# A change to a kernel

A Trainium2 kernel in raw Bass. Each change is traced through the code before it is run; then its result is given, and at the end why.

## The inputs

From the reference program:

~~~python
D_MODEL = 1024
BATCH = 1
SEQ = 256
DEPTH = 2
EPS = 1e-6
HEAD_DIM = 64
ROPE_THETA = 10000.0
BLOCK = 128
SWA_HEADS = 8
SWA_KV_HEADS = 2
SWA_WINDOW = BLOCK
DSA_HEADS = 8
DSA_KV_HEADS = 2
IDX_HEADS = 4
IDX_DIM = 64
DSA_TOPK = 256
RET_HEADS = 4
RET_KEY_DIM = 64
RET_VAL_DIM = 128
RET_CHUNK = 128
POOL_WINDOWS = (2, 4, 8, 16)
POOL_GROUP_DIM = 128
N_BRANCH = 4
BRANCH_WIDTH = 512
MEM_LEN = 256
X_HEADS = 4
X_HEAD_DIM = D_MODEL // X_HEADS
D_FF = (7 * D_MODEL) // 2
N_EXPERTS = 8
TOP_K = 2
IN_SIZES = (
    SWA_HEADS * HEAD_DIM, SWA_KV_HEADS * HEAD_DIM, SWA_KV_HEADS * HEAD_DIM,
    DSA_HEADS * HEAD_DIM, DSA_KV_HEADS * HEAD_DIM, DSA_KV_HEADS * HEAD_DIM,
    IDX_HEADS * IDX_DIM, IDX_DIM, IDX_HEADS,
    RET_HEADS * RET_KEY_DIM, RET_HEADS * RET_KEY_DIM, RET_HEADS * RET_VAL_DIM, RET_HEADS * RET_VAL_DIM,
    len(POOL_WINDOWS) * POOL_GROUP_DIM,
    N_BRANCH * D_MODEL,
)
D_IN = sum(IN_SIZES)
kernel_name = "hybrid_gated_parallel_mixer_block"
def setup_inputs(seed: int = 0) -> dict:
    key = jax.random.key(seed)
    ks = jax.random.split(key, 24)
    f32 = jnp.float32
    n_dense = (DEPTH + 1) // 2
    n_moe = DEPTH // 2
    n_pool = len(POOL_WINDOWS)
    xw = X_HEADS * X_HEAD_DIM
    def dense(k, shape, fan_in):
        return jax.random.normal(k, shape, f32) * (fan_in ** -0.5)
    def gain(k, shape, scale=0.02):
        return 1.0 + scale * jax.random.normal(k, shape, f32)
    return {
        "x": jax.random.normal(ks[0], (BATCH, SEQ, D_MODEL), f32),
        "mem": jax.random.normal(ks[1], (BATCH, MEM_LEN, D_MODEL), f32),
        "positions": jnp.arange(SEQ, dtype=jnp.int32)[None, :]
        + jax.random.randint(ks[2], (BATCH, 1), 0, 1024, dtype=jnp.int32),
        "norm_mix": gain(ks[3], (DEPTH, D_MODEL)),
        "w_in": dense(ks[4], (DEPTH, D_MODEL, D_IN), D_MODEL),
        "attn_sink": 0.5 * jax.random.normal(ks[5], (DEPTH, SWA_HEADS), f32),
        "w_branch": dense(ks[6], (DEPTH, N_BRANCH, BRANCH_WIDTH, D_MODEL), BRANCH_WIDTH),
        "w_out": dense(ks[7], (DEPTH, D_MODEL, D_MODEL), D_MODEL),
        "pool_w": dense(ks[8], (DEPTH, n_pool, POOL_GROUP_DIM, POOL_GROUP_DIM), POOL_GROUP_DIM),
        "pool_scale": gain(ks[9], (DEPTH, n_pool * POOL_GROUP_DIM), 0.1),
        "norm_cross": gain(ks[10], (DEPTH, D_MODEL)),
        "norm_mem": gain(ks[11], (DEPTH, D_MODEL)),
        "w_xq": dense(ks[12], (DEPTH, D_MODEL, xw), D_MODEL),
        "w_xkv": dense(ks[13], (DEPTH, D_MODEL, 2 * xw), D_MODEL),
        "w_xo": dense(ks[14], (DEPTH, xw, D_MODEL), xw),
        "norm_ffn": gain(ks[15], (DEPTH, D_MODEL)),
        "dense_w_gu": dense(ks[16], (n_dense, D_MODEL, 2 * D_FF), D_MODEL),
        "dense_w_down": dense(ks[17], (n_dense, D_FF, D_MODEL), D_FF),
        "router_w": dense(ks[18], (n_moe, D_MODEL, N_EXPERTS), D_MODEL),
        "moe_w_gu": dense(ks[19], (n_moe, N_EXPERTS, D_MODEL, 2 * D_FF), D_MODEL),
        "moe_w_down": dense(ks[20], (n_moe, N_EXPERTS, D_FF, D_MODEL), D_FF),
        "norm_final": gain(ks[21], (D_MODEL,)),
    }
def setup_inputs(seed=0):
    import zlib
    import numpy as np
    out = dict(_drawn_inputs(seed))
    spreads = {}
    factors = {'attn_sink': 4.372, 'norm_cross': 2.667, 'norm_final': 2.747}
    for name, (base, spread) in spreads.items():
        noise = np.random.default_rng([zlib.crc32(name.encode()), seed]).standard_normal(out[name].shape)
        drawn = base * np.exp(spread * noise) if base else spread * noise
        out[name] = __import__('jax').numpy.asarray(drawn.astype(out[name].dtype))
    for name, factor in factors.items():
        out[name] = (out[name] * factor).astype(out[name].dtype)
    return out
~~~

## The kernel

This version passes the check below. Parts that the changes do not touch are left out, as marked.

~~~python
import math
from contextlib import ExitStack
import numpy as np
import concourse.bass as bass
from concourse import mybir
F32 = mybir.dt.float32
F32R = mybir.dt.float32r
I32 = mybir.dt.int32
U32 = mybir.dt.uint32
ALU = mybir.AluOpType
ACT = mybir.ActivationFunctionType
AX = mybir.AxisListType
P = 128
EPS = 1e-6
ROPE_THETA = 10000.0
HEAD_DIM = 64
# ... lines 17 to 34 left out
ROUTE_IDS = 6
# ... lines 36 to 43 left out
RING = 36864
UNIT = 512
XUNITS = 2
XW = [2048, 1536]
ROWS = 4
# ... lines 49 to 58 left out
        for half in range(2):
# ... lines 60 to 80 left out
class Signal:
    def __init__(self, sem, steps):
        self.sem, self.steps = sem, list(steps)
    def at(self, turn, step):
        return turn * len(self.steps) + (self.steps.index(step) + 1)
# ... lines 86 to 91 left out
    pieces, freed_by, before, at = [], [], [], 0
# ... lines 93 to 127 left out
def build(nc, x_in, mem_in, positions, norm_mix, w_in, attn_sink, w_branch, w_out, pool_w, pool_scale,
          norm_cross, norm_mem, w_xq, w_xkv, w_xo, norm_ffn, dense_w_gu, dense_w_down, router_w,
          moe_w_gu, moe_w_down, norm_final, out):
    DEPTH, D = norm_mix.shape
    T = x_in.shape[1]
    NT = T // P
    KD = D // P
    E, F = moe_w_down.shape[1], moe_w_down.shape[2]
# ... lines 136 to 141 left out
    JOB = plan_job()
    PIECES, FREED_BY = plan_ring(JOB, E)
# ... lines 144 to 154 left out
    with ctx:
        def sb(name, shape, dt=F32):
            return ctx.enter_context(nc.sbuf_tensor(name, shape, dt))
        def sb_shared(name, shape, low_name, low_shape):
            with nc.sbuf_tensor(name, shape, F32) as plain:
                pass
            return plain, sb(low_name, low_shape, F32R)
        def sem(name):
            return ctx.enter_context(nc.semaphore(name))
        x = sb("x", [P, NT, D])
        tok, tok_low = sb_shared("tok", [P, NT, D], "tok_low", [P, NT * D])
        memT = sb("memT", [P, KD, T])
        with nc.sbuf_tensor("ring", [P, RING], F32) as ring:
# ... lines 168 to 184 left out
        ident = sb("ident", [P, P])
# ... lines 186 to 199 left out
        eps_sb = sb("eps_sb", [P, 1])
        ones, triu, slots_iota = (pool_m1[:, i, :] for i in range(3))
        ss = sb("ss", [P, NT])
        rt = sb("rt", [P, NT])
        rs_mix = sb("rs_mix", [P, NT])
# ... lines 205 to 210 left out
        sm = sb("sm", [P, 8])
# ... lines 212 to 260 left out
        final_gain = got
# ... lines 262 to 264 left out
        gained = flat_heads[:, 0:1024]
# ... lines 266 to 277 left out
        N_MORE = E + ROUTE_IDS
# ... lines 279 to 287 left out
        bank = [ctx.enter_context(nc.psum_tensor(f"bank{i}", [P, 512], F32)) for i in range(8)]
        gate_banks, up_banks = (bank[0:2], bank[2:4], bank[4:6]), (bank[6:8], bank[0:2], bank[2:4])
        down_banks, row_banks, pick_bank = bank[4:6], bank[6:8], bank[0]
        first_gather = [bank[4][:, 0:256], bank[5][:, 0:256], bank[6][:, 0:256], bank[7][:, 256:512]]
        logits, earlier_members = bank[7][:, 0:16], bank[7][:, 64:66]
        placed, members_of = bank[7][:, 80:96], bank[7][:, 96:112]
        def acc(c, t):
            return bank[2 * c.parity + t]
        def small(layer, name):
            return bank[4 + small_bank[layer][name]]
# ... lines 298 to 310 left out
        kv_landed = [sem(f"kv_landed{i}") for i in range(2)]
        up_landed = [sem(f"up_landed{i}") for i in range(2)]
        hi_done = sem("hi_done")
# ... lines 314 to 319 stand in the diff
        bank_free = [Signal(sem(f"bank_free{b}"), [f"{l} {s}" for l in range(DEPTH) for s in SMALL[l] if small_bank[l][s] == b])
                     for b in range(4)]
        acc_free = [Signal(sem(f"acc_free{q}"), [c.name for c in CHUNKS if c.parity == q and c.name not in ("bq", "aq", "rqk")]) for q in range(2)]
# ... lines 323 to 327 left out
        setup_free = sem("setup_free")
        norm_names = ["mix", "cross", "ffn"]
        norm_act = Signal(sem("norm_act"), [f"{n} {s}" for n in norm_names for s in ("sq", "root")])
        norm_dve = Signal(sem("norm_dve"), [f"{n} {s}" for n in norm_names for s in ("sq", "inv")])
# ... lines 332 to 339 stand in the diff
                                        "tB0", "tB1", "mem 0", "mem 2", "mem 4", "mem 6", "m0", "m1", "m2", "m3"]
                        + [f"c{i}" for i in range(4)]
                        + ["xp00", "xp10", "xt0", "xt1", "xp01", "xp11", "xt2", "xt3"] + [f"f{i}" for i in range(4)])
        values_hi = Signal(sem("values_hi"), ["xkv2", "xkv3"])
        mem_split = Signal(sem("mem_split"), ["0", "2", "4", "6"])
        mem_scaled = sem("mem_scaled")
        turned_hi = Signal(sem("turned_hi"), TURNED)
        turned_lo = Signal(sem("turned_lo"), TURNED)
        mem_turned = Signal(sem("mem_turned"), ["w0", "w1", "w2", "w3"])
        ROPE_CHUNKS = ["idx", "bq", "kv", "aq", "rqk"]
        rope_mult = Signal(sem("rope_mult"), [f"{c}{t}" for c in ROPE_CHUNKS for t in range(NT)])
        rope_add = Signal(sem("rope_add"), [f"{c}{t}" for c in ROPE_CHUNKS for t in range(NT)])
        weigh = Signal(sem("weigh"), [f"{t} head{h}" for t in range(NT) for h in range(4)])
        rank = Signal(sem("rank"), [f"{t} {s}" for t in range(NT) for s in
# ... lines 354 to 356 left out
        soft_dve = {g: Signal(sem(f"soft_dve_{g}"), ["max", "sunk", "shift", "sink shift", "total", "inv"]
                              if g[0] == "a" else ["max", "shift", "inv"]) for g in GROUPS}
        soft_normed = sem("soft_normed")
        branch_split = Signal(sem("branch_split"), ["A", "B"])
        soft_act = {g: Signal(sem(f"soft_act_{g}"), ["exp"] + (["sink exp"] if g[0] == "a" else [])) for g in GROUPS}
        ret_act = Signal(sem("ret_act"), ["squares", "root"])
        ret_dve = Signal(sem("ret_dve"), ["inv"])
        up_added = Signal(sem("up_added"), [f"{b}{h}" for b in "CAB" for h in range(2)])
        xsoft_dve = Signal(sem("xsoft_dve"), [f"{s}{i}" for i in range(2) for s in ("max", "shift0", "shift", "inv", "normed")])
        dense_tr = Signal(sem("dense_tr"), ["tr"])
        dense_silu = Signal(sem("dense_silu"), ["silu"])
        dense_hid = Signal(sem("dense_hid"), ["hid"])
        dense_hi = Signal(sem("dense_hi"), ["hi"])
        dense_lo = Signal(sem("dense_lo"), ["lo"])
        dense_acc = Signal(sem("dense_acc"), ["half0", "half1"])
        units = [str(v) for v in range(XUNITS)]
        ffn_silu = Signal(sem("ffn_silu"), [str(g) for g in range(GROUPS_X)])
        ffn_hid = Signal(sem("ffn_hid"), units)
        ffn_tr = Signal(sem("ffn_tr"), units)
# ... lines 376 to 386 left out
        pick_copied = sem("pick_copied")
        tables_ready = sem("tables_ready")
        x_gathered = sem("x_gathered")
        first_gathered_full = sem("first_gathered_full")
# ... lines 391 to 397 stand in the diff
        groups_full = sem("groups_full")
        groups_copied = sem("groups_copied")
        first_rows = sem("first_rows")
# ... lines 401 to 410 left out
            return (b[0] + (b[1] // SLOTS + 1)) * 16
        def expert_pieces(j, o):
            return PIECES[j][o] if isinstance(j, int) and j < E else SPARE_PIECES[o]
# ... lines 414 to 423 stand in the diff
            needs = [number(plus(EXPERTS_BASE, i)) + 1 for i in slots]
            if hi > 2 * half:
                needs.append(chunk_at(DEPTH - 1, "xq3"))
            if hi > 2 * half + 8 * UNIT and lo < 2 * half + 16 * UNIT:
                needs.append(number(plus(EXPERTS_BASE, SLOTS - 1)) + 1)
            return max(needs, default=0)
        def expert_done(j, o):
            return j * len(JOB) + o + 1
        def rows_of(strip):
            return slice(strip * GROUP, (strip + 1) * GROUP)
        G0, U0, D0, D1 = 0, 8, 16, 20
        PICKS_AT = D0 + 1
# ... lines 436 to 448 left out
        def chunk_source(name, i, layer):
# ... lines 450 to 466 left out
            if name in TURNED:
                lo = int(name[-1]) * 256
                return {"k": w_xkv, "q": w_xq}[name[1]][layer, :, lo:lo + 256].rearrange("(k p) n -> p k n", p=P)
            lo = int(name[-1]) * 512
# ... lines 471 to 478 left out
        def expert_source(e, o):
            which, at = JOB[o]
            if which == "d":
                rows = P * ROWS
                return moe_w_down[0, bass.ds(e, 1), at * rows:(at + 1) * rows, :].rearrange("a (p k) n -> p (a k n)", k=ROWS)
            col = "gu".index(which) * F
            return moe_w_gu[0, bass.ds(e, 1), at * P:(at + 1) * P, col:col + F].rearrange("a p n -> p (a n)")
# ... lines 486 to 518 left out
        def _(sp):
            def start(dst, src, landed=inputs_landed):
                sp.dma_start(dst, src).then_inc(landed, 16)
            def load_block(b, src, width=UNIT):
                sp.wait_ge(block_used, number(b) + 1)
                sp.dma_start(raw[:, slot(b), :, 0:width], src).then_inc(raw_landed[slot(b)], 16)
            def load_expert(e, o, j):
                if not isinstance(j, int):
                    if SPARE_FREED_BY[o] is None:
                        sp.wait_ge(expert_used, expert_done(j - 1, len(JOB) - 1))
                    else:
                        sp.wait_ge(expert_used, expert_done(j, SPARE_FREED_BY[o]))
                elif FREED_BY[j][o] is None:
                    needs = opening_needs(o)
                    if needs[0]:
                        sp.wait_ge(block_used, needs[0])
                    if needs[1]:
# ... lines 536 to 541 stand in the diff
                    at += hi - lo
            def opening_needs(o):
                used = max(before_experts(lo, hi) for lo, hi in PIECES[0][o])
                return used, int(max(hi for lo, hi in PIECES[0][o]) > (2 * SLOTS * 4 + 16) * UNIT)
            def load_planned(n):
# ... lines 547 to 553 left out
                elif c.name[:3] in ("upA", "upB"):
                    branch, half = "ABCD".index(c.name[2]), int(c.name[3])
                    rows = w_branch[layer, branch, :, half * 512:(half + 1) * 512].rearrange("(g m d) n -> g d m n", g=2, d=64)
                    sp.wait_ge(block_used, number((0, n)) + 1)
                    sp.dma_start(raw[0:64, n % SLOTS, :, :], rows[0]).then_inc(raw_landed[n % SLOTS], 16)
                    sp.dma_start(raw[64:128, n % SLOTS, :, :], rows[1]).then_inc(up_landed[half], 16)
                elif c.name == "kv":
                    load_block((0, n), chunk_source("kv", i, layer), 256)
                    sp.dma_start(raw[:, n % SLOTS, :, 256:512], chunk_source("kv second", i, layer)).then_inc(kv_landed[i], 16)
                elif c.name in TURNED:
                    sp.wait_ge(block_used, number((0, n)) + 1)
                    sp.dma_start(turned_view(raw, (0, n)), chunk_source(c.name, i, layer)).then_inc(raw_landed[n % SLOTS], 16)
# ... lines 566 to 594 left out
            sp.wait_ge(routed, 1)
# ... lines 596 to 600 left out
            n_more = sp.value_load(route_i[0:1, N_MORE:N_MORE + 1], min_val=0, max_val=ROUTE_IDS)
# ... lines 602 to 606 left out
            sp.wait_ge(x_scaled, n_more + (E - 1))
            sp.nop()
            sp.dma_start(final_gain, norm_final.rearrange("(a d) -> a d", a=1).broadcast_to([P, D])).then_inc(final_landed, 16)
            for half in range(2):
                cols = slice(half * 512, (half + 1) * 512)
                sp.wait_ge(final_rows, 1 + half)
                sp.dma_start(out[0, 0:P, cols], tok[:, 0, cols]).then_inc(stored, 16)
            sp.wait_ge(last_rows, 1)
            sp.dma_start(out[0, P:T, 0:512], tok[:, 1, 0:512]).then_inc(stored, 16)
            sp.wait_ge(stored, 16 * 4)
        @block.gpsimd
        def _(gp):
# ... lines 619 to 631 left out
            for j in range(32):
                inv = np.float32(1.0) / np.float32(ROPE_THETA) ** (np.float32(2 * j) / np.float32(HEAD_DIM))
# ... lines 634 to 718 left out
        def _(act):
            def hi(b, width=UNIT):
# ... lines 721 to 735 left out
            def square_sum(src, junk, own, turn, step):
                act.activation(junk[:, 0, :], src[:, 0, :], ACT.Square, accum_out=ss[:, 0:1]).then_inc(own.sem, 1)
                act.wait_ge(own.sem, own.at(turn, step))
            def root_of_mean(own, other, turn, step):
                act.wait_ge(other.sem, other.at(turn, step))
                act.activation(rt[:, :], ss[:, :], ACT.Sqrt, bias=eps_sb[:, 0:1], scale=1.0 / D).then_inc(own.sem, 1)
# ... lines 742 to 744 left out
            def split_gain(layer, name, dst, kind, q):
                act.wait_ge(small_full.sem, full_at(layer, name))
                for i, k in enumerate((2 * q, 2 * q + 1)):
                    ins = act.activation(dst[:, 0, k, :], small(layer, name)[:, i * T:(i + 1) * T], ACT.Copy,
                                         scale=gain_at(layer, kind, k))
                ins.then_inc(act_hi.sem, 1)
            def split_pool(layer, i):
                act.wait_ge(small_full.sem, full_at(layer, f"pooly{i}"))
                for j in range(2):
                    g = 2 * i + j
                    ins = act.activation(stat1[:, 0, g, :], small(layer, f"pooly{i}")[:, j * T:(j + 1) * T], ACT.Copy,
                                         scale=gains[:, 64 + 4 * layer + g:65 + 4 * layer + g])
# ... lines 757 to 783 left out
            def exps(layer, g):
# ... lines 785 to 787 left out
                for h in range(8):
                    ins = act.activation(scores[:, h, 0:nk], scores[:, h, 0:nk], ACT.Exp, bias=snm[:, h:h + 1],
                                         scale=0.125, accum_out=ssum[:, h:h + 1])
# ... lines 791 to 794 left out
            def relu(layer, name, lo, nk):
                act.wait_ge(small_full.sem, full_at(layer, name))
                (act.activation(relu_sb[:, lo:4:2, 0:nk],
                                       small(layer, name)[:, 0:2 * nk].rearrange("p (h n) -> p h n", h=2), ACT.Relu,
                                       scale=0.125)).then_inc(bank_sem(layer, name), 1)
# ... lines 800 to 804 left out
            def heads_copied(layer, name):
                lo, hi_, by = head_tiles[name]
# ... lines 807 to 816 left out
            def retention_sums(layer):
                for t in range(NT):
                    act.wait_ge(small_full.sem, full_at(layer, f"ro{t}"))
                    for h in range(4):
                        ins = act.activation(o_buf[:, 0, t, h * P:(h + 1) * P], small(layer, f"ro{t}")[:, h * P:(h + 1) * P], ACT.Square,
                                             accum_out=rss[:, t, h:h + 1])
# ... lines 823 to 873 left out
            def work(layer, name, i):
# ... lines 875 to 992 left out
                elif at == ("xo1", 1):
# ... lines 994 to 996 left out
                    else:
# ... lines 998 to 1002 left out
                        act.activation(part_logits[:, :], bank[0][:, 0:T], ACT.Copy).then_inc(groups_copied, 1)
                        root_of_mean(norm_act, norm_dve, layer, "ffn sq")
            def router_rows(name, q):
                act.wait_ge(small_full.sem, full_at(1, name))
                for i, k in enumerate((2 * q, 2 * q + 1)):
                    ins = act.activation(feed_t[:, k, :], small(1, name)[:, i * T:(i + 1) * T], ACT.Copy,
                                         scale=gain_at(1, "ffn", k))
                ins.then_inc(bank_sem(1, name), 1)
            def dense_work(which, u, i):
# ... lines 1012 to 1015 left out
                if which == "g" and i == 1:
                    if u == 0:
                        act.wait_ge(norm_dve.sem, norm_dve.at(0, "ffn inv"))
# ... lines 1019 to 1053 left out
            def expert_job(j, first, last=False):
# ... lines 1055 to 1062 left out
                act.activation(turned_pick, pick_bank[:, :].rearrange("p (b t) -> p b t", b=2), ACT.Copy).then_inc(pick_copied, 1)
                act.wait_ge(expert_used, expert_done(j, len(JOB) - 1))
# ... lines 1065 to 1104 left out
            act.wait_ge(norm_dve.sem, norm_dve.at(1, "ffn inv"))
            act.activation(tok[:, 0, :], x[:, 0, :], ACT.Copy, scale=rs_ffn[:, 0:1])
            act.activation(tok[:, 1, :], x[:, 1, :], ACT.Copy, scale=rs_ffn[:, 1:2]).then_inc(tokens_act, 1)
# ... lines 1108 to 1110 left out
            act.activation(rt_exp, rt_diff, ACT.Exp).then_inc(route_act, 1)
            expert_job(0, True)
            act.wait_ge(routed, 1)
            n_jobs = act.value_load(route_i[0:1, N_MORE:N_MORE + 1], min_val=0, max_val=ROUTE_IDS) + E
# ... lines 1115 to 1129 stand in the diff
            act.wait_ge(last_rows, 2)
            act.dma_start(out[0, P:T, 512:1024], tok[:, 1, 512:1024]).then_inc(stored, 16)
        @block.vector
        def _(dve):
            def lo(b, width=UNIT):
# ... lines 1135 to 1137 left out
            def lo_planned(n):
# ... lines 1139 to 1141 left out
                lo((0, n), UNIT if layer == "dense" else c.n)
            def square_sum(src, junk, own):
                dve.scalar_tensor_tensor(out=junk[:, 1, :], in0=src[:, 1, :], scalar=1.0, in1=src[:, 1, :],
                                                op0=ALU.mult, op1=ALU.mult, accum_out=ss[:, 1:2]).then_inc(own.sem, 1)
# ... lines 1146 to 1148 left out
            def scale_of_sums(rs, own, other, turn, pre):
                dve.wait_ge(other.sem, other.at(turn, f"{pre}root"))
                dve.reciprocal(rs[:, :], rt[:, :]).then_inc(own.sem, 1)
                dve.wait_ge(own.sem, own.at(turn, f"{pre}inv"))
# ... lines 1153 to 1192 left out
            def split_rows(layer, name, k0, t):
                dve.wait_ge(act_hi.sem, act_hi.at(layer, name))
                cols = slice(t * P, (t + 1) * P)
                (dve.tensor_tensor(stat1[:, 1, k0:k0 + 4, cols],
                                          small(layer, name)[:, :].rearrange("p (k n) -> p k n", k=4),
                                          f32_of(stat1[:, 0, k0:k0 + 4, cols]), ALU.subtract)).then_inc(bank_sem(layer, name), 1)
            def split_branch(layer, letter, k0):
                for t in range(NT):
                    cols = slice(t * P, (t + 1) * P)
# ... lines 1202 to 1219 left out
            def rotate(layer, name):
# ... lines 1221 to 1225 left out
                for t in range(NT):
                    if n:
                        dve.wait_ge(rope_add.sem, rope_add.at(layer, f"{ROPE_CHUNKS[n - 1]}{t}"))
                    src, scale = acc(c, t), rs_mix[:, t:t + 1]
# ... lines 1230 to 1284 left out
            def soft_start(layer, g):
                t, sig = int(g[1]), soft_dve[g]
                nk, banks = P * (t + 1), 2 * (t + 1)
# ... lines 1288 to 1310 left out
                if g[0] == "a":
# ... lines 1312 to 1316 left out
                    dve.tensor_scalar(snm[:, :], sm[:, :], -1.0, None, ALU.mult).then_inc(sig.sem, 1)
                    dve.tensor_tensor(sds[:, :], sink_sb[:, layer, :], sm[:, :], ALU.subtract).then_inc(sig.sem, 1)
                else:
                    dve.tensor_scalar(snm[:, :], smx[:, :], -0.125, None, ALU.mult).then_inc(sig.sem, 1)
            def soft_end(layer, g):
# ... lines 1322 to 1328 left out
                dve.reciprocal(sinv[:, :], ssum[:, :]).then_inc(sig.sem, 1)
                dve.wait_ge(sig.sem, sig.at(layer, "inv"))
# ... lines 1331 to 1348 left out
            def retention_normed(layer):
                dve.wait_ge(ret_act.sem, ret_act.at(layer, "root"))
                dve.reciprocal(rrs[:, :, :], rrt[:, :, :]).then_inc(ret_dve.sem, 1)
                dve.wait_ge(ret_dve.sem, ret_dve.at(layer, "inv"))
                dve.wait_ge(acc_free[CH["rg"].parity].sem, acc_free[CH["rg"].parity].at(layer, "rg"))
                for t in range(NT):
                    for h in range(4):
                        cols = slice(h * P, (h + 1) * P)
# ... lines 1357 to 1360 left out
            def gated(layer, name, between=None):
                branch, half, c = name[2], int(name[3]), CH[name]
                cols = slice(half * 512, (half + 1) * 512)
# ... lines 1364 to 1374 left out
            def residual(layer, name):
# ... lines 1376 to 1378 left out
                for t in range(NT):
# ... lines 1380 to 1383 left out
                    xs = x[:, t, half * 512:(half + 1) * 512]
# ... lines 1385 to 1390 left out
            def cross_start(layer, i):
# ... lines 1392 to 1397 left out
                for t in range(NT):
                    cols = slice(4 * t + 2 * i, 4 * t + 2 * i + 2)
# ... lines 1400 to 1436 left out
            def work_of(layer, name, i):
# ... lines 1438 to 1446 left out
                elif at == ("bq", 0):
                    if layer == 0:
                        dve.wait_ge(mem_landed, 16)
                        scale_of_rows(tok, mem_junk, rs_mem, mem_dve, mem_act, 0, "")
                        for t in range(NT):
                            dve.tensor_scalar(tok[:, t, :], tok[:, t, :], rs_mem[:, t:t + 1], None, ALU.mult).then_inc(mem_scaled, 1)
# ... lines 1453 to 1568 left out
                elif at == ("xo0", 1):
                    residual(layer, "xo0")
                    if layer:
                        dve.wait_ge(acc_free[CH["xo0"].parity].sem, acc_free[CH["xo0"].parity].at(layer, "xo0"))
                        dve.tensor_reduce(group_sum, ident[:, :].rearrange("p (g e) -> p e g", g=4)[:, 0:8, :], AX.X, ALU.add)
                        dve.memset(bank[0][:, 0:T], 0.0).then_inc(groups_zeroed, 1)
# ... lines 1575 to 1591 left out
            def hidden_split(u, first):
                dve.wait_ge(dense_hi.sem, dense_hi.at(u, "hi"))
                for t in range(NT):
                    cols = slice(t * P, (t + 1) * P)
# ... lines 1596 to 1598 left out
            def dense_work(which, u, i):
# ... lines 1600 to 1615 left out
                if which == "d":
# ... lines 1617 to 1622 left out
                    for t in range(NT):
                        xs = x[:, t, i * 512:(i + 1) * 512]
                        ins = dve.tensor_tensor(xs, xs, bank[4 + 2 * i + t][:, :], ALU.add)
                    ins.then_inc(dense_acc.sem, 1)
            def expert_hidden(j, v, first):
# ... lines 1628 to 1632 left out
                else:
                    dve.wait_ge(expert_used, expert_done(j, D0 - 1))
# ... lines 1635 to 1659 left out
            def picks(j):
                dve.wait_ge(slots_chosen, j + 1)
                if isinstance(j, int):
# ... lines 1663 to 1668 left out
            def scattered(j):
                for i in range(2 * NT):
                    t, half = i // 2, i % 2
                    xs = x[:, t, half * 512:(half + 1) * 512]
                    dve.wait_ge(scatter_full, j * (2 * NT) + (i + 1))
                    dve.tensor_tensor(xs, xs, row_banks[half][:, :], ALU.add).then_inc(scatter_added, 1)
            def expert_job(j, first, last=False):
# ... lines 1676 to 1680 left out
                expert_hidden(j, 1, first)
                expert_turned(j, 1)
                if not last:
# ... lines 1684 to 1693 stand in the diff
                return rt_area[:, at:at + NT * n].rearrange("p (t e) -> p t e", t=NT)
            top, idx, idx_f = of_tokens(16), of_tokens(32), of_tokens(48)
            first_member, first_place, first_slot = (rt_area[:, a:a + NT] for a in (0, 2, 4))
# ... lines 1697 to 1701 left out
            order_of, numbers = ids[:, 0:E], slots_iota[:, 0:E]
# ... lines 1703 to 1821 left out
            dve.tensor_copy(gains[:, 0:16], bank[0][:, 0:16]).then_inc(setup_free, 1)
# ... lines 1823 to 1858 left out
            expert_job(0, True)
            dve.wait_ge(routed, 1)
            n_jobs = dve.value_load(route_i[0:1, N_MORE:N_MORE + 1], min_val=0, max_val=ROUTE_IDS) + E
# ... lines 1862 to 1882 stand in the diff
            def product(dst, stationary, k, cols, b, low, kt, n, start, stop):
                x_hi, x_lo = stationary[:, 0, k, cols], stationary[:, 1, k, cols]
                wh, wl = w_hi[:, slot(b), kt, 0:n], low[:, kt, 0:n]
                pe.matmul(dst, x_hi, wh, start=start, stop=False)
                pe.matmul(dst, x_hi, wl, start=False, stop=False)
                return pe.matmul(dst, x_lo, wh, start=False, stop=stop)
            def consume(b, stationary, k0, dsts, n, first, last, low=in_place_lo, between=None, signal_rows=False):
# ... lines 1890 to 1892 left out
                for t, dst in enumerate(dsts):
                    if t and between is not None:
                        between()
                    for kt in range(4):
                        if opening and t == 0:
                            opening_piece(kt)
                        ins = product(dst[:, 0:n], stationary, k0 + kt, slice(t * P, (t + 1) * P), b, low(b), kt, n,
# ... lines 1900 to 1927 left out
            def scores_of(layer, g):
                t, q0, kt_ = int(g[1]), (5 if g[0] == "a" else 0), (4 if g[0] == "a" else 9)
                nk, banks = P * (t + 1), 2 * (t + 1)
# ... lines 1931 to 1977 left out
            def pooled(layer):
# ... lines 1979 to 1981 left out
                for i in range(2):
                    b = opened(layer, f"pool{i}")
                    for j in range(2):
                        g, at = 2 * i + j, j * T
                        cols = slice(g * P, (g + 1) * P)
# ... lines 1987 to 2012 left out
            def retention_outs(layer):
                released(layer, "rv")
                for t in range(NT):
                    b = opened(layer, f"ro{t}")
                    for h in range(4):
                        if t == 0:
                            emptied(layer, f"st{h}")
                        cols = slice(h * P, (h + 1) * P)
# ... lines 2021 to 2061 left out
            def last_feed_rows():
                names = ["f2", "f3"]
                banks = [opened(1, name) for name in names]
# ... lines 2065 to 2088 left out
            def after(layer, name, i):
# ... lines 2090 to 2092 left out
                elif at == ("idx", 0) and layer == 0:
                    pe.wait_ge(more_landed, 4 * 16)
                    b = opened(0, "gains")
                    pe.transpose(b[:, 0:56], more_rows, ident[0:56, 0:56]).then_inc(small_full.sem, 1)
# ... lines 2097 to 2215 left out
            def turned_products(layer, c, b, moving):
                pe.wait_ge(lo_done, number(b) + (1 + SLOTS))
                wh, wl = turned_view(w_hi, b), turned_view(low_in_place, b)
                for k0 in (0, 4):
# ... lines 2220 to 2223 left out
                    for j in range(2):
                        cols = slice(j * P, (j + 1) * P)
# ... lines 2226 to 2258 left out
            def dense_unit_block(which, u, i):
                b = dense_block(which, u, i)
                if which == "d":
                    if i == 0:
                        pe.wait_ge(dense_lo.sem, dense_lo.at(u, "lo"))
# ... lines 2264 to 2282 left out
            def up_products(j, o, g, v):
                which, k = JOB[o]
                dst = (gate_banks if which == "g" else up_banks)[g][v]
                b, hi = 4 * v, 4 * v + slab(v) // P
                while b < hi:
# ... lines 2288 to 2290 left out
                    cols = slice((b - 4 * v) * P, (b - 4 * v + n) * P)
# ... lines 2292 to 2308 left out
            def up_blocks_by_half(j, groups):
                for v in range(XUNITS):
                    for o in range(D0 - UP_TAIL, D0):
                        if v == 0:
                            pe.wait_ge(expert_landed[o], expert_in(j, o))
                        for g in range(groups):
# ... lines 2315 to 2317 left out
                        elif o == D0 - 1:
                            ins.then_inc(up_halved, 1)
            def down_products(j, o, groups):
                v, m0 = (0, (o - D0) * ROWS) if o < D1 else (1, (o - D1) * ROWS)
# ... lines 2322 to 2327 stand in the diff
                            ins = pe.matmul(down_banks[0][rows_of(2 * h + a), :], hidden[:, a, m0 + n, :], ring[:, at:at + 512],
                                            start=(opens and n == 0), stop=(ends and n == ROWS - 1))
                    if groups < GROUPS_X or n % 2 == 0:
                        continue
                    for a in range(2):
                        for h in range(2):
                            at = ring_at(j, o, (n - 1 + a) * D + h * 512)
                            ins = pe.matmul(down_banks[1][rows_of(2 * h + a), :], hidden[:, 2, m0 + n - 1 + a, :], ring[:, at:at + 512],
                                            start=(opens and n == 1), stop=(ends and n == ROWS - 1))
                ins.then_inc(expert_used, 1)
            def expert_ready(j, o, first):
                if o == G0 and not first:
                    pe.wait_ge(x_scaled, j)
                    pe.wait_ge(pick_copied, j)
# ... lines 2342 to 2348 left out
                elif o == D0:
                    pe.wait_ge(ffn_tr.sem, ffn_tr.at(j, "0"))
                    if not first:
                        pe.wait_ge(y_copied_act, j)
# ... lines 2353 to 2359 stand in the diff
                        ins = pe.matmul(first_gather[q][:, i * CAP:(i + 1) * CAP], tok[:, t, kt * P:(kt + 1) * P],
                                        pick[:, t, :], start=(t == 0), stop=(t == NT - 1))
                ins.then_inc(first_gathered_full, 1)
            def rows_of_next(j, groups):
                pe.wait_ge(picks_made, j + 1)
                pe.wait_ge(ffn_hid.sem, ffn_hid.at(j, "1"))
                for g in range(groups):
# ... lines 2367 to 2370 left out
                ins.then_inc(rows_full, 1)
                for b in range(2):
                    for t in range(NT):
# ... lines 2374 to 2395 stand in the diff
                        up_blocks_by_half(j, groups)
                    if D0 - UP_TAIL <= o < D0:
                        continue
                    expert_ready(j, o, first)
                    if o < D0:
                        up_block(j, o, groups, first)
                    else:
                        down_products(j, o, groups)
                    if o in SCATTER_AT and not first:
                        t = SCATTER_AT.index(o)
                        if t == 0:
                            outputs_ready(j - 1)
                        else:
                            pe.wait_ge(scatter_added, j * (2 * NT) - 2)
# ... lines 2410 to 2415 stand in the diff
            pe.transpose(bank[0][:, 0:16], gain_rows, ident[0:16, 0:16]).then_inc(setup_full, 1)
            for q in range(2):
                pe.wait_ge(x_landed[q], 16)
# ... lines 2419 to 2439 left out
            groups_of = [GROUPS_X - (JOB_ORDER[j] >= E - LIGHT) for j in range(E)] + [GROUPS_X]
            for j in range(E - 1):
                expert_job(j, j == 0, groups_of[j], groups_of[j - 1], groups_of[j + 1])
            pe.wait_ge(routed, 1)
            n_more = pe.value_load(route_i[0:1, N_MORE:N_MORE + 1], min_val=0, max_val=ROUTE_IDS)
            expert_job(E - 1, False, groups_of[E - 1], groups_of[E - 2], GROUPS_X)
            with pe.If(n_more < 1):
                scatter_last(E - 1, groups_of[E - 1])
# ... lines 2448 to 2453 stand in the diff
        "moe_w_gu", "moe_w_down", "norm_final"]
def kernel(**inputs):
    import numpy as _np
# ... lines 2457 to 2469 left out
~~~

## The check

Each version is built for the chip and then run in the instruction-level simulator with its race detector on. The run must end, and the outputs must be finite and agree with the reference within bounds. A version can fail by a data race, a semaphore race, a deadlock, NaN or inf, wrong values, a read of memory that it has not written, or a refusal by the build. The simulator fills memory that was never written with NaN and refuses most reads of bytes that still belong to an earlier tile.

## Change 1, to the kernel above

~~~diff
--- before.py
+++ after.py
@@ -314,6 +314,7 @@
         lo_done = sem("lo_done")
         block_used = sem("block_used")
         expert_landed = [sem(f"expert_landed{i}") for i in range(len(JOB))]
+        last_row_landed = [sem(f"last_row_landed{n}") for n in range(ROWS)]
         expert_used = sem("expert_used")
         up_halved = sem("up_halved")
         small_full = Signal(sem("small_full"), [f"{l} {s}" for l in range(DEPTH) for s in SMALL[l]])
@@ -332,8 +333,8 @@
         mem_act = Signal(sem("mem_act"), ["sq", "root"])
         mem_dve = Signal(sem("mem_dve"), ["sq", "inv"])
         tokens_act = sem("tokens_act")
-        ends_act = Signal(sem("ends_act"), ["sq0", "root0", "sq1", "root1"])
-        ends_dve = Signal(sem("ends_dve"), ["gained", "inv0", "inv1"])
+        ends_act = Signal(sem("ends_act"), ["sq", "root"])
+        ends_dve = Signal(sem("ends_dve"), ["gained0", "gained1", "sum", "inv"])
         final_rows = sem("final_rows")
         last_rows = sem("last_rows")
         act_hi = Signal(sem("act_hi"), [f"h{i}" for i in range(4)] + ["pooly0", "pooly1", "tC0", "tC1", "tA0", "tA1",
@@ -391,7 +392,6 @@
         scatter_full = sem("scatter_full")
         scatter_added = sem("scatter_added")
         last_full = sem("last_full")
-        last_added = sem("last_added")
         route_full = sem("route_full")
         rows_added = sem("rows_added")
         groups_zeroed = sem("groups_zeroed")
@@ -414,10 +414,16 @@
         def ring_at(j, o, n):
             a, b = expert_pieces(j, o)[0]
             return (a + n) % RING
+        def by_row(j, o):
+            return isinstance(j, int) and (j, o) == (E - 1, len(JOB) - 1)
         def expert_in(j, o):
+            fixed = [0 if by_row(i, o) else len(PIECES[i][o]) for i in range(E)]
             if isinstance(j, int) and j < E:
-                return 16 * sum(len(PIECES[i][o]) for i in range(j + 1))
-            return j * 16 + 16 * (sum(len(PIECES[i][o]) for i in range(E)) - (E - 1))
+                return 16 * sum(fixed[:j + 1])
+            return j * 16 + 16 * (sum(fixed) - (E - 1))
+        def row_pieces(j, o, n):
+            at = ring_at(j, o, n * D)
+            return [(at, at + D, 0)] if at + D <= RING else [(at, RING, 0), (0, at + D - RING, RING - at)]
         def before_experts(lo, hi):
             half = SLOTS * 4 * UNIT
             slots = [i for i in range(SLOTS) for a in (0, half) if a + i * 4 * UNIT < hi and lo < a + (i + 1) * 4 * UNIT]
@@ -536,6 +542,11 @@
                         sp.wait_ge(groups_full, needs[1])
                 else:
                     sp.wait_ge(expert_used, expert_done(*FREED_BY[j][o]))
+                if by_row(j, o):
+                    for n in range(ROWS):
+                        for lo, hi, at in row_pieces(j, o, n):
+                            sp.dma_start(ring[:, lo:hi], expert_source(e, o)[:, n * D + at:n * D + at + hi - lo]).then_inc(last_row_landed[n], 16)
+                    return
                 at = 0
                 for lo, hi in expert_pieces(j, o):
                     sp.dma_start(ring[:, lo:hi], expert_source(e, o)[:, at:at + hi - lo]).then_inc(expert_landed[o], 16)
@@ -1115,15 +1126,17 @@
             with act.Fori(1, n_jobs - 1) as j:
                 expert_job(j, False)
             expert_job(n_jobs - 1, False, True)
-            act.wait_ge(last_added, 2)
-            act.activation(tok[:, 0, :], x[:, 0, :], ACT.Square, accum_out=ss[:, 0:1]).then_inc(ends_act.sem, 1)
-            act.wait_ge(ends_act.sem, ends_act.at(0, "sq0"))
-            act.activation(rt[:, 0:1], ss[:, 0:1], ACT.Sqrt, bias=eps_sb[:, 0:1], scale=1.0 / D).then_inc(ends_act.sem, 1)
-            act.wait_ge(last_added, 4)
-            act.activation(tok[:, 1, :], x[:, 1, :], ACT.Square, accum_out=ss[:, 1:2]).then_inc(ends_act.sem, 1)
-            act.wait_ge(ends_act.sem, ends_act.at(0, "sq1"))
-            act.activation(rt[:, 1:2], ss[:, 1:2], ACT.Sqrt, bias=eps_sb[:, 0:1], scale=1.0 / D).then_inc(ends_act.sem, 1)
-            act.wait_ge(ends_dve.sem, ends_dve.at(0, "inv1"))
+            for t in range(NT):
+                for half in range(2):
+                    act.wait_ge(last_full, 2 * t + half + 1)
+                    if t:
+                        act.wait_ge(ends_dve.sem, ends_dve.at(0, f"gained{half}"))
+                    ins = act.activation(tok[:, t, half * 512:(half + 1) * 512], bank[2 * t + half][:, :], ACT.Square,
+                                         accum_out=(ss, sm)[half][:, t:t + 1])
+            ins.then_inc(ends_act.sem, 1)
+            act.wait_ge(ends_dve.sem, ends_dve.at(0, "sum"))
+            act.activation(rt[:, :], ss[:, :], ACT.Sqrt, bias=eps_sb[:, 0:1], scale=1.0 / D).then_inc(ends_act.sem, 1)
+            act.wait_ge(ends_dve.sem, ends_dve.at(0, "inv"))
             for half in range(2):
                 cols = slice(half * 512, (half + 1) * 512)
                 act.activation(tok[:, 1, cols], gained[:, cols], ACT.Copy, scale=rs_mix[:, 1:2]).then_inc(last_rows, 1)
@@ -1684,10 +1697,6 @@
                     gathered(j + 1)
                 dve.wait_ge(expert_used, expert_done(j, len(JOB) - 1))
                 dve.tensor_copy(y_sb[:, 1, :], down_banks[1][:, :]).then_inc(y_copied_dve, 1)
-            def last_scattered(t, half):
-                dve.wait_ge(last_full, 2 * t + half + 1)
-                xs = x[:, t, half * 512:(half + 1) * 512]
-                dve.tensor_tensor(xs, xs, bank[2 * t + half][:, :], ALU.add).then_inc(last_added, 1)
             def step(ins):
                 link(ins, route_dve)
             def of_tokens(at, n=8):
@@ -1862,21 +1871,19 @@
             with dve.Fori(1, n_jobs - 1) as j:
                 expert_job(j, False)
             expert_job(n_jobs - 1, False, True)
-            for t in range(NT):
-                for half in range(2):
-                    last_scattered(t, half)
-            dve.wait_ge(last_added, 4)
             dve.wait_ge(final_landed, 16)
-            dve.tensor_tensor(gained, x[:, 1, :], final_gain, ALU.mult).then_inc(ends_dve.sem, 1)
-            dve.wait_ge(ends_act.sem, ends_act.at(0, "root0"))
-            dve.reciprocal(rs_mix[:, 0:1], rt[:, 0:1]).then_inc(ends_dve.sem, 1)
-            dve.wait_ge(ends_dve.sem, ends_dve.at(0, "inv0"))
             for half in range(2):
                 cols = slice(half * 512, (half + 1) * 512)
-                if half:
-                    dve.wait_ge(ends_act.sem, ends_act.at(0, "root1"))
-                    dve.reciprocal(rs_mix[:, 1:2], rt[:, 1:2]).then_inc(ends_dve.sem, 1)
-                dve.scalar_tensor_tensor(out=tok[:, 0, cols], in0=x[:, 0, cols], scalar=rs_mix[:, 0:1], in1=final_gain[:, cols],
+                dve.wait_ge(last_full, NT + half + 1)
+                dve.tensor_tensor(gained[:, cols], bank[2 + half][:, :], final_gain[:, cols], ALU.mult).then_inc(ends_dve.sem, 1)
+            dve.wait_ge(ends_act.sem, ends_act.at(0, "sq"))
+            dve.tensor_tensor(ss[:, :], ss[:, :], sm[:, 0:NT], ALU.add).then_inc(ends_dve.sem, 1)
+            dve.wait_ge(ends_act.sem, ends_act.at(0, "root"))
+            dve.reciprocal(rs_mix[:, :], rt[:, :]).then_inc(ends_dve.sem, 1)
+            dve.wait_ge(ends_dve.sem, ends_dve.at(0, "inv"))
+            for half in range(2):
+                cols = slice(half * 512, (half + 1) * 512)
+                dve.scalar_tensor_tensor(out=tok[:, 0, cols], in0=bank[half][:, :], scalar=rs_mix[:, 0:1], in1=final_gain[:, cols],
                                          op0=ALU.mult, op1=ALU.mult).then_inc(final_rows, 1)
         @block.tensor
         def _(pe):
@@ -2322,6 +2329,8 @@
                 hidden = (hidden0_t, hidden1_t)[v]
                 opens, ends = o == D0, o == len(JOB) - 1
                 for n in range(ROWS):
+                    if by_row(j, o):
+                        pe.wait_ge(last_row_landed[n], 16 * len(row_pieces(j, o, n)))
                     for h in range(2):
                         for a in range(2):
                             at = ring_at(j, o, n * D + h * 512)
@@ -2353,7 +2362,8 @@
                         pe.wait_ge(y_copied_dve, j)
                 elif o == D1:
                     pe.wait_ge(ffn_tr.sem, ffn_tr.at(j, "1"))
-                pe.wait_ge(expert_landed[o], expert_in(j, o))
+                if not by_row(j, o):
+                    pe.wait_ge(expert_landed[o], expert_in(j, o))
             def gather(q):
                 for i, kt in enumerate((2 * q, 2 * q + 1)):
                     for t in range(NT):
@@ -2374,22 +2384,24 @@
                         at = (2 * b + t) * P
                         ins = pe.transpose(pick_bank[:, at:at + P], gate_pick[:, t, b * P:(b + 1) * P], ident[:, :])
                 ins.then_inc(pick_turned, 1)
-            def scatter(t, banks, full, groups):
+            def scatter(t, banks, full, groups, opens=True):
                 for b in range(groups - 1):
                     for h in range(2):
                         rows = slice(64 * h, 64 * h + 64)
                         ins = pe.matmul(banks[h][:, :], turned_pick[rows, b, t * P:(t + 1) * P], y_sb[rows, b, :],
-                                        start=(b == 0), stop=(b == groups - 2))
+                                        start=(opens and b == 0), stop=(b == groups - 2))
                         if b == groups - 2:
                             ins.then_inc(full, 1)
             def outputs_ready(j):
                 pe.wait_ge(y_copied_act, j + 1)
                 pe.wait_ge(y_copied_dve, j + 1)
                 pe.wait_ge(pick_copied, j + 1)
+            def rows_in_bank(k):
+                pe.matmul(bank[k][:, :], ident[:, :], x[:, k // 2, k % 2 * 512:(k % 2 + 1) * 512], start=True, stop=False)
             def scatter_last(j, groups):
                 outputs_ready(j)
                 for t in range(NT):
-                    scatter(t, bank[2 * t:2 * t + 2], last_full, groups)
+                    scatter(t, bank[2 * t:2 * t + 2], last_full, groups, False)
             def expert_job(j, first, groups=GROUPS_X, groups_before=GROUPS_X, groups_next=GROUPS_X):
                 for o in range(len(JOB)):
                     if o == D0 - UP_TAIL:
@@ -2410,6 +2422,10 @@
                         scatter(t, row_banks, scatter_full, groups_before)
                     if o == PICKS_AT:
                         rows_of_next(j, groups_next)
+                    if isinstance(j, int) and j == E - 1 and D0 + 2 <= o < D0 + 2 + 2 * NT:
+                        if o == D0 + 2:
+                            pe.wait_ge(pick_copied, E)
+                        rows_in_bank(o - D0 - 2)
             pe.sem_inc(block_used, SLOTS)
             pe.wait_ge(consts_ready, 1)
             pe.wait_ge(gains_landed, 16)
@@ -2448,6 +2464,9 @@
             with pe.If(n_more > 0):
                 with pe.Fori(0, n_more) as k:
                     expert_job(k + E, False)
+                pe.wait_ge(pick_copied, n_more + E)
+                for k in range(2 * NT):
+                    rows_in_bank(k)
                 scatter_last(n_more + (E - 1), GROUPS_X)
 _INS = ["x", "mem", "positions", "norm_mix", "w_in", "attn_sink", "w_branch", "w_out", "pool_w", "pool_scale",
         "norm_cross", "norm_mem", "w_xq", "w_xkv", "w_xo", "norm_ffn", "dense_w_gu", "dense_w_down", "router_w",
~~~

### Trace

1. Hunks in order.
- New semaphores `last_row_landed[0..3]`.
- `ends_act` becomes sq=1, root=2; `ends_dve` becomes gained0=1, gained1=2, sum=3, inv=4.
- `last_added` is removed.
- `by_row`, `row_pieces` added; `expert_in` drops the pieces of (E-1, last o).
- SP loads that block row by row into `ring`.
- ACT tail: Square reads `bank[0..3]`, writes `tok`, accumulates into `ss` and `sm`; one Sqrt.
- DVE `last_scattered` is removed.
- DVE tail: `gained` from `bank[2+half]`, `ss += sm`, reciprocal, `tok[:,0]` from `bank[half]`.
- PE `down_products` waits per row; `expert_ready` skips its wait for that block.
- `scatter` takes `opens`; `rows_in_bank(k)` seeds `bank[k]` with `ident` times `x`; `scatter_last` never starts a group.
- Seeds are issued inside job 7 at o = 18..21, and again after the `n_more` loop.

2. Sizes. E=8, NT=2, D=1024, ROWS=4, F=3584. Each down block covers 512 rows, so there are 7 of them; with D0=16, len(JOB)=23, o=16..19 belongs to unit 0 (XW 2048) and o=20..22 to unit 1 (XW 1536). `by_row` is true only for (7, 22).

3. Row loads. For n=0..3, `row_pieces` gives ring[at:at+1024], or two pieces on wrap, whose source offsets are `n*D` and `n*D + RING - at`. PE waits for `16 * len(row_pieces)` on `last_row_landed[n]`, which is every increment that semaphore ever gets. PE reads `ring_at(j,o,n*D+h*512)`, the same start as `row_pieces`. With three groups the odd trip reads rows n-1 and n, both already waited for. The free-space wait `FREED_BY[7][22]` stands above the new branch. Closed.

4. `expert_in` for a dynamic job j=8, o=22. Let S be the sum of pieces of experts 0..6. The semaphore holds 16·S after the static jobs; the formula gives 128 + 16·S − 112 = 16·S + 16, one more DMA. For j=9 it gives 16·S + 32. The old formula had the same one DMA per spare step, now shifted by the dropped term. `by_row` tests `isinstance` first, so register values of j return False. The counts agree.

5. Seeding bank 0 at o=18. Bank 0 is `pick_bank`. In job j, `rows_of_next` at o=17 transposes into it, and ACT copies it to `turned_pick` with `.then_inc(pick_copied, 1)`, so the count is j+1 after job j, which matches `outputs_ready`. `pe.wait_ge(pick_copied, E)` is 8, the copy of job 7, so the seed comes after that read. Can the wait hang? ACT's copy stands before `act.wait_ge(expert_used, expert_done(j, len(JOB) - 1))`, so it does not need the end of job 7. The ACT lines before the copy (1055 to 1062) are left out.

6. Banks 0..3 are also gate and up banks. DVE's reads of the up banks produce `ffn_hid`, and they follow DVE's wait on `ffn_silu`, which ACT posts after its gate reads; `rows_of_next` waits `ffn_hid.at(j, "1")` at o=17, before any seed. Which banks the rows product uses is left out. After o=18 the PE work of job 7 writes at most banks 4, 5 (down) besides the further seeds, each in its own bank, so no `start=True` of job 7 clears a bank already seeded.

7. The new PE read of `x`. `rows_in_bank(k)` at o=18+k reads `x[:,0,0:512]`, `x[:,0,512:]`, `x[:,1,0:512]`, `x[:,1,512:]`. The writer is DVE `scattered`: `dve.tensor_tensor(xs, xs, row_banks[half], ALU.add).then_inc(scatter_added, 1)`, four adds per job. PE's scatter of job j−1 happens inside job j at `SCATTER_AT`. In job 7 that is `scattered(6)`, raising `scatter_added` from 24 to 28. Which wait orders the seed after these adds? The printed wait is `pe.wait_ge(scatter_added, j * (2 * NT) - 2)` = 26, which covers only the t=0 adds. The t=1 adds (27, 28) have no new wait. The removed DVE adds were behind them on DVE itself, each after a wait on `last_full`; the new read is PE's.

8. Is there a transitive order? In DVE `expert_job` the printed tail is `expert_hidden(j, 1)`, `expert_turned(j, 1)`, `gathered(j+1)`, the y copy, and no `scattered` call is printed among these. If the call lies in lines 1676 to 1680, ahead of `expert_hidden(j, 1)`, then PE's wait on `ffn_hid.at(7,"1")` at o=17 follows a DVE instruction issued after all four adds. `SCATTER_AT` and those lines are left out, so the printed code neither shows nor breaks this order. In the `n_more > 0` path the same holds: the last loop job finishes its o=17 wait before the reseed.

9. The `n_more > 0` path. On the chip, job 8's gate products overwrite the job-7 seeds in the columns that they write, and open their own groups. Reseed follows `pick_copied >= n_more + 8`, the copy of the last job n_more+7, and uses `start=True`, so stale bits are cleared. Nobody reads the discarded seeds.

10. Accumulation. The seed is a [128,128] fp32 identity by a [128,512] fp32 slice, one bank, all four quadrants. The Trainium skill, PSUM, names an identity matmul with `first_mm` as the way to put a non-zero seed, and says later matmuls without it add where the bit is set. `scatter` then adds with `start=False`: t=0 into banks 0, 1, t=1 into banks 2, 3, rows 0:64 for h=0 and 64:128 for h=1, each row tile in its own bank. `last_full` reaches 1, 2, 3, 4 for banks 0, 1, 2, 3. The full-height seed precedes them by at least `down_products` of o=22 in the static path.

11. Bank collisions in the tail. The same page warns that ACT and DVE reading one bank collide. Banks 2, 3: DVE reads after `last_full >= 3, 4` and posts gained0, gained1; ACT at t=1 waits for `gained{half}` before reading the same bank. While ACT reads bank 2, DVE may read bank 3, a different bank. Banks 0, 1: ACT reads first; DVE reads them only after waits on sq and root. Ordered in both cases.

12. Sums. `ss[:,t]` takes half 0, `sm[:,t]` half 1; `sm` is [P,8], columns 0, 1 are written before the add. The increment rides on the fourth Square; ACT's queue is strict FIFO by the PSUM page, and DVE waits sq=1 before `ss + sm`. ACT waits sum=3, posts root=2; DVE posts inv=4 and waits on it before using `rs_mix`. No cycle: ACT needs gained before sq, and DVE posts gained without waiting on ACT. Each wait value has one possible poster.

13. `tok` and `gained`. ACT's junk writes to `tok[:,0]` precede sq; DVE overwrites after inv, then `final_rows`. `tok[:,1]` junk is overwritten by ACT after the inv wait, which also covers `gained`. Each DVE instruction has at most one PSUM tensor input. The earliest junk write now waits on `last_full >= 1`, after all PE gathers from `tok`. The `gained` write lost `last_added >= 4` but waits `last_full >= 3`, later than job 7's products; its alias `flat_heads` is left out.

14. Weighing. Counts, the static path's accumulation flags and tail bank sharing all close on printed lines. The riskiest new access is `rows_in_bank` reading `x[:,1,:]` after DVE's adds 27 and 28; the closing line is `pe.wait_ge(ffn_hid.sem, ffn_hid.at(j, "1"))` at o=17, provided `scattered` precedes `expert_hidden(j, 1)` in the omitted lines. No printed line shows a certain fault, so the forecast is a pass, with a data race on `x` as the leading alternative.

Verdict before the run: it passes the check (chance of passing: 64 in 100).

### Result

The version passed the check.

## Why change 1 passed

A near version failed with a data race:

~~~text
PsumBankConflict: PSUM bank conflict (core 0): Activation READ(bank2) and the earlier DVE READ(bank2) both use PSUM bank 2, partitions 0-31, and nothing orders them: the earlier instruction is DVE instruction #1065 and engine Activation is only synchronized with DVE instructions through #1064.
Prior Instruction I-5187 : DVE TensorTensor wait:S[last_full]>=4 out=[dt.float32@heads_t_set:[[4352, 128], [1, 512]]] in=[dt.float32@bank2_set:[[512, 128], [1, 512]], dt.float32@gate_set:[[1024, 128], [1, 512]]] op=AluOpType.mult 
[cut]
~~~

From that version to this one:

~~~diff
--- before.py
+++ after.py
@@ -334,6 +334,6 @@
         mem_dve = Signal(sem("mem_dve"), ["sq", "inv"])
         tokens_act = sem("tokens_act")
-        ends_act = Signal(sem("ends_act"), ["sq0", "root0", "sq1", "root1"])
-        ends_dve = Signal(sem("ends_dve"), ["sum0", "gained", "inv0", "sum1", "inv1"])
+        ends_act = Signal(sem("ends_act"), ["sq", "root"])
+        ends_dve = Signal(sem("ends_dve"), ["gained0", "gained1", "sum", "inv"])
         final_rows = sem("final_rows")
         last_rows = sem("last_rows")
@@ -1130,10 +1130,12 @@
                 for half in range(2):
                     act.wait_ge(last_full, 2 * t + half + 1)
+                    if t:
+                        act.wait_ge(ends_dve.sem, ends_dve.at(0, f"gained{half}"))
                     ins = act.activation(tok[:, t, half * 512:(half + 1) * 512], bank[2 * t + half][:, :], ACT.Square,
                                          accum_out=(ss, sm)[half][:, t:t + 1])
-                ins.then_inc(ends_act.sem, 1)
-                act.wait_ge(ends_dve.sem, ends_dve.at(0, f"sum{t}"))
-                act.activation(rt[:, t:t + 1], ss[:, t:t + 1], ACT.Sqrt, bias=eps_sb[:, 0:1], scale=1.0 / D).then_inc(ends_act.sem, 1)
-            act.wait_ge(ends_dve.sem, ends_dve.at(0, "inv1"))
+            ins.then_inc(ends_act.sem, 1)
+            act.wait_ge(ends_dve.sem, ends_dve.at(0, "sum"))
+            act.activation(rt[:, :], ss[:, :], ACT.Sqrt, bias=eps_sb[:, 0:1], scale=1.0 / D).then_inc(ends_act.sem, 1)
+            act.wait_ge(ends_dve.sem, ends_dve.at(0, "inv"))
             for half in range(2):
                 cols = slice(half * 512, (half + 1) * 512)
@@ -1870,26 +1872,18 @@
                 expert_job(j, False)
             expert_job(n_jobs - 1, False, True)
-            def summed(t):
-                dve.wait_ge(ends_act.sem, ends_act.at(0, f"sq{t}"))
-                dve.tensor_tensor(ss[:, t:t + 1], ss[:, t:t + 1], sm[:, t:t + 1], ALU.add).then_inc(ends_dve.sem, 1)
-            def inverted(t):
-                dve.wait_ge(ends_act.sem, ends_act.at(0, f"root{t}"))
-                dve.reciprocal(rs_mix[:, t:t + 1], rt[:, t:t + 1]).then_inc(ends_dve.sem, 1)
             dve.wait_ge(final_landed, 16)
-            summed(0)
-            dve.wait_ge(last_full, 4)
             for half in range(2):
                 cols = slice(half * 512, (half + 1) * 512)
-                ins = dve.tensor_tensor(gained[:, cols], bank[2 + half][:, :], final_gain[:, cols], ALU.mult)
-            ins.then_inc(ends_dve.sem, 1)
-            inverted(0)
-            dve.wait_ge(ends_dve.sem, ends_dve.at(0, "inv0"))
+                dve.wait_ge(last_full, NT + half + 1)
+                dve.tensor_tensor(gained[:, cols], bank[2 + half][:, :], final_gain[:, cols], ALU.mult).then_inc(ends_dve.sem, 1)
+            dve.wait_ge(ends_act.sem, ends_act.at(0, "sq"))
+            dve.tensor_tensor(ss[:, :], ss[:, :], sm[:, 0:NT], ALU.add).then_inc(ends_dve.sem, 1)
+            dve.wait_ge(ends_act.sem, ends_act.at(0, "root"))
+            dve.reciprocal(rs_mix[:, :], rt[:, :]).then_inc(ends_dve.sem, 1)
+            dve.wait_ge(ends_dve.sem, ends_dve.at(0, "inv"))
             for half in range(2):
                 cols = slice(half * 512, (half + 1) * 512)
                 dve.scalar_tensor_tensor(out=tok[:, 0, cols], in0=bank[half][:, :], scalar=rs_mix[:, 0:1], in1=final_gain[:, cols],
                                          op0=ALU.mult, op1=ALU.mult).then_inc(final_rows, 1)
-                if half == 0:
-                    summed(1)
-            inverted(1)
         @block.tensor
         def _(pe):
~~~

The change moves the final norm's reads from `x` in SBUF to `bank[0]` to `bank[3]`, so ACT and DVE both read every one of those banks. The rule that decides the case comes from the Trainium skill, PSUM — Partial Sum Buffer: two engines on one bank and quadrant collide, read against read included. The message agrees with it.

In the near version the last wait before DVE read `bank[2 + half]` was `dve.wait_ge(last_full, 4)`, its earlier wait on `sq0` covers only ACT's t=0 Squares, and the only waits directly before ACT's Squares at t=1 were on `last_full` 3 and 4. ACT's latest DVE wait was `sum0`, posted by the add just before the `gained` multiply. That matches the message: synchronized "through #1064", while I-5187, the read of bank 2, is #1065.

The line that holds is `act.wait_ge(ends_dve.sem, ends_dve.at(0, f"gained{half}"))` under `if t:`. Each multiply now increments `ends_dve` itself, to 1 for bank 2 and to 2 for bank 3, before ACT reads that bank. DVE posts both without waiting on `ends_act`, so no cycle forms. Banks 0 and 1 are read by ACT first, and DVE reads them after `sq` and `root`.

The simulator pass says nothing about the chip; a chip run is not run.

The trace in hindsight. Step 11 decided it: it named the read-against-read collision on banks 2 and 3 and closed it with the `gained{half}` wait, the line the near version lacked. Step 14 ranked the `x` read of `rows_in_bank` above that risk. Steps 7 and 8 left its order after adds 27 and 28 of `scatter_added` open on left-out lines (`SCATTER_AT`, the place of `scattered`); the race detector found no race in this run. Steps 5, 6 and 13 also rested on left-out lines. Whether the `n_more > 0` path of steps 4 and 9 was taken is not shown.

To carry over. When a change makes ACT and DVE read a result straight from PSUM, list the readers of each bank and find a semaphore wait between the two engines' reads; a shared wait on the matmul's semaphore orders neither read against the other.
